# A change to a kernel

A Trainium2 kernel in Tile. Each change is traced through the code before it is run; then its result is given, and at the end why.

## The inputs

From the reference program:

~~~python
D_MODEL = 1024
BATCH = 1
SEQ = 256
DEPTH = 1
DEC_BATCH = 1
DEC_SEQ = 32
PAST_LEN = 256
CHUNK = 64
A_HEADS = 4
A_HEAD_DIM = 256
A_WIDTH = A_HEADS * A_HEAD_DIM
B_HEADS = 8
B_HEAD_DIM = 128
B_WIDTH = B_HEADS * B_HEAD_DIM
IDX_HEADS = 8
IDX_DIM = 64
TOPK_MAX = 256
Q_BLOCK = 16
N_BUCKETS = 32
MAX_DISTANCE = 128
LN_EPS = 1e-5
HEAD_NORM_EPS = 1e-6
DN_ALPHA = (2 * DEPTH) ** 0.25
DN_BETA = (8 * DEPTH) ** -0.25
COL_SIZES = (A_WIDTH, A_WIDTH, A_WIDTH, A_WIDTH, A_WIDTH, A_HEADS, A_HEADS,
             B_WIDTH, B_WIDTH, B_WIDTH, B_WIDTH, IDX_HEADS * IDX_DIM, IDX_DIM, IDX_HEADS,
             D_MODEL, D_MODEL)
IN_COLS = sum(COL_SIZES)
kernel_name = 'hybrid_mlstm_dsa_stream_step'
_drawn_inputs = setup_inputs
def setup_inputs(seed: int = 0) -> dict:
    key = jax.random.key(seed)
    ks = jax.random.split(key, 20)
    nrm = lambda i, shape: jax.random.normal(ks[i], shape, jnp.float32)
    return {
        'x_prompt': nrm(0, (BATCH, SEQ, D_MODEL)),
        'x_sample': nrm(1, (DEC_BATCH, DEC_SEQ, D_MODEL)),
        'cache_k': nrm(2, (DEC_BATCH, PAST_LEN, B_HEADS, B_HEAD_DIM)),
        'cache_v': nrm(3, (DEC_BATCH, PAST_LEN, B_HEADS, B_HEAD_DIM)),
        'cache_idx_k': nrm(4, (DEC_BATCH, PAST_LEN, IDX_DIM)),
        'state_C': nrm(5, (DEC_BATCH, A_HEADS, A_HEAD_DIM, A_HEAD_DIM)) * 0.1,
        'state_n': nrm(6, (DEC_BATCH, A_HEADS, A_HEAD_DIM)) * 0.5,
        'state_m': nrm(7, (DEC_BATCH, A_HEADS)),
        'w_in': nrm(8, (D_MODEL, IN_COLS)) * (D_MODEL ** -0.5),
        'b_gates': jnp.concatenate([0.1 * nrm(9, (A_HEADS,)),
                                    jnp.linspace(3.0, 6.0, A_HEADS, dtype=jnp.float32) + 0.01 * nrm(10, (A_HEADS,))]),
        'a_norm_g': 1.0 + 0.01 * nrm(11, (A_WIDTH,)),
        'w_out_a': nrm(12, (A_WIDTH, D_MODEL)) * (A_WIDTH ** -0.5) * DN_BETA,
        'w_out_b': nrm(13, (B_WIDTH, D_MODEL)) * (B_WIDTH ** -0.5) * DN_BETA,
        'w_o': nrm(14, (D_MODEL, D_MODEL)) * (D_MODEL ** -0.5) * DN_BETA,
        'rel_bias': 0.2 * nrm(15, (N_BUCKETS, B_HEADS)),
        'ln_g': 1.0 + 0.01 * nrm(16, (D_MODEL,)),
        'ln_b': 0.01 * nrm(17, (D_MODEL,)),
    }
def setup_inputs(seed=0):
    import zlib
    import numpy as np
    out = dict(_drawn_inputs(seed))
    spreads = {}
    factors = {'cache_k': 4.35,
     'cache_v': 3.473,
     'cache_idx_k': 3.929,
     'a_norm_g': 8.0,
     'w_out_b': 2.891,
     'rel_bias': 8.0,
     'ln_g': 5.714,
     'ln_b': 5.743}
    for name, (base, spread) in spreads.items():
        noise = np.random.default_rng([zlib.crc32(name.encode()), seed]).standard_normal(out[name].shape)
        drawn = base * np.exp(spread * noise) if base else spread * noise
        out[name] = __import__('jax').numpy.asarray(drawn.astype(out[name].dtype))
    for name, factor in factors.items():
        out[name] = (out[name] * factor).astype(out[name].dtype)
    return out
~~~

## The kernel

This version passes the check below. Parts that the changes do not touch are left out, as marked.

~~~python
from collections import defaultdict
from contextlib import ExitStack
import numpy as np
import concourse.bass as bass
import concourse.tile as tile
from concourse import mybir
from concourse._compat import with_exitstack
F32 = mybir.dt.float32
F32R = mybir.dt.float32r
BF = mybir.dt.bfloat16
AF = mybir.ActivationFunctionType
OP = mybir.AluOpType
# ... lines 13 to 15 left out
D = 1024
TP = 256
TS = 32
T = TP + TS
KT = D // 128
AH, AD = 4, 256
# ... lines 22 to 27 stand in the diff
HEAD_EPS = 1e-6
NREL = 576
REL0 = 287
MASK = -1e30
NOT_ADMISSIBLE = -3.0e38
TAKEN = -3.39e38
TAKEN_LIMIT = -3.2e38
SIZES = [("qa", 1024), ("ka", 1024), ("va", 1024), ("oa", 1024), ("za", 1024), ("ia", 4), ("fa", 4),
         ("qb", 1024), ("kb", 1024), ("vb", 1024), ("zb", 1024), ("qi", 512), ("ki", 64), ("wi", 8),
         ("ga", 1024), ("gb", 1024)]
START = {}
# ... lines 39 to 59 left out
ORDER = tile_order()
NT = len(ORDER)
POS = {t: i for i, t in enumerate(ORDER)}
def ap_of(t, offset, dims):
    return bass.AP(tensor=t.tensor, offset=t.offset + offset, ap=dims)
@with_exitstack
def body(ctx, tc, a, o):
    nc = tc.nc
    pe, act, dve, pool, sp = nc.tensor, nc.scalar, nc.vector, nc.gpsimd, nc.sync
    P = ctx.enter_context(tc.tile_pool(name="keep", bufs=1))
# ... lines 70 to 72 left out
    def sb(name, shape, dt=F32, tag=None, bufs=1):
        return P.tile(shape, dt, name=name, tag=tag or name, bufs=bufs)
    def bank(name, n=512):
        return ps.tile([128, 512], F32, name=name, tag="side", bufs=6)
    jobs = defaultdict(list)
    procs = []
    def at(slot, fn, *args):
        jobs[slot].append((fn, args))
    def start(slot, gen):
        at(slot, procs.append, gen)
    store, lazy = {}, {}
# ... lines 84 to 156 stand in the diff
        pe.matmul(pa[:8, :512], lhsT=relb, rhs=oneh[:, :512], start=True, stop=True)
        pb = bank("rb1")
# ... lines 159 to 180 stand in the diff
    gnat = sb("gnat", [128, 2, 3, 4])
# ... lines 182 to 196 stand in the diff
        store["ig"], store["z"] = ig, z
        act.activation(ig, p[64:68, :T], AF.Identity, bias=small[:, 0:1])
        act.activation(z, p[96:100, :T], AF.Identity, bias=small[:, 1:2])
        start(cur[0] + 1, gates())
        start(cur[0] + 1, index_weights())
        at(cur[0] + 3, lambda: sp.dma_start(o["idx_k"], kiT[0:64]))
    def index_weights():
        sm = store["sm"]
        p = bank("wn_p")
# ... lines 206 to 213 left out
        for i in range(4):
            dve.tensor_copy(ws[32 * i:32 * i + 32], wn[:TS, 2, 2 * i:2 * i + 2])
    def gates():
        ig, z = store["ig"], store["z"]
        t = [store["gt"][:, 2 + i] for i in range(4)]
        ones = store["gt"][:, 6]
        dve.memset(ones, 1.0)
        dve.scalar_tensor_tensor(t[0], z, -1.0, z, op0=OP.mult, op1=OP.max)
        yield
# ... lines 223 to 229 stand in the diff
        dve.tensor_scalar(t[2], t[1], 1.0 / 17.0, None, op0=OP.mult)
        for k in range(7, 0, -1):
            dve.scalar_tensor_tensor(t[2], t[2], 1.0 / (2 * k + 1), t[1], op0=OP.add, op1=OP.mult)
            if k % 3 == 0:
                yield
        dve.scalar_tensor_tensor(t[2], t[2], 1.0, t[0], op0=OP.add, op1=OP.mult)
# ... lines 236 to 238 left out
        dve.scalar_tensor_tensor(lf, t[2], -2.0, t[0], op0=OP.mult, op1=OP.add)
# ... lines 240 to 257 left out
        wst = sb("wsr", [4, T], tag="sg", bufs=3)
        act.activation(emn, m, AF.Exp, scale=-1.0)
# ... lines 260 to 268 left out
        for q, src in enumerate((g, emn, wst)):
# ... lines 270 to 273 left out
            pe.transpose(p[:TS, c:c + 4], src[:, TP:T], ident[:4, :4])
        dve.tensor_copy(gnat, p[:, 0:24].rearrange("p (a b c) -> p a b c", a=2, b=3))
        for h in range(AH):
            dve.tensor_copy(gns[32 * h:32 * h + 32], p[:TS, 24 + h:36:4])
        yield
        pb = bank("dec_p")
        pe.matmul(pb[:, 0:4], lhsT=ones[:, :128], rhs=dg, start=True, stop=True)
        for h in range(AH):
            pe.matmul(pb[:, 4 + 32 * h:36 + 32 * h], lhsT=sel[:, h], rhs=ums, start=True, stop=True)
# ... lines 283 to 304 stand in the diff
        srel = [sb(f"srel{i}", [128, T], tag="ba", bufs=2) for i in range(2)]
        for par in range(2):
            q = bank(f"ixs{par}")
# ... lines 308 to 357 stand in the diff
        for i in range(4):
            dve.tensor_scalar(mks[32 * i:32 * i + 32], accs, TAKEN_LIMIT, MASK, op0=OP.is_gt, op1=OP.mult)
        yield
        for h in range(0, 8, 2):
            dve.tensor_tensor(bm[:, h:h + 2], bm[:, h:h + 2], mk[:, None, :].to_broadcast([128, 2, 384]), OP.add)
# ... lines 363 to 368 stand in the diff
    cv = sb("cv", [128, 2, D], tag="cv")
    obT = qbT
# ... lines 371 to 378 stand in the diff
        for b in range(2):
            pe.transpose(p[:, 128 * b:128 * b + 128], vt[:, 128 * b:128 * b + 128], ident)
# ... lines 381 to 390 stand in the diff
            pe.matmul(q[32 * i:32 * i + 32, 0:256], lhsT=qbT[:, h, TP:T], rhs=lazy["ckT"][:, h], start=True, stop=True)
            pe.matmul(q[32 * i:32 * i + 32, 256:T], lhsT=qbT[:, h, TP:T], rhs=kbT[:, h, TP:T], start=True, stop=True)
        lg = sb(f"lgs{g}", [128, 384], tag="lg", bufs=3)[:, :T]
        st = sb(f"sts{g}", [128, 4], tag="st", bufs=3)
        dve.scalar_tensor_tensor(lg, q[:, :T], scale, bms[:, g], op0=OP.mult, op1=OP.add)
        dve.tensor_reduce(st[:, 0:1], lg, axis=AX.X, op=OP.max, negate=True)
        act.activation(lg, lg, AF.Exp, bias=st[:, 0:1], accum_out=st[:, 2:3])
        dve.reciprocal(st[:, 1:2], st[:, 2:3])
        dve.tensor_scalar(lg, lg, st[:, 1:2], None, op0=OP.mult)
        yield
        yield
        p = bank(f"aspt{g}")
        for b in range(2):
            pe.transpose(p[:, 128 * b:128 * b + 128], lg[:, 128 * b:128 * b + 128], ident)
# ... lines 405 to 421 stand in the diff
        for i, s in enumerate(parts):
            act.activation(lg[:, s], lg[:, s], AF.Exp, bias=st[:, i:i + 1], accum_out=st[:, 4 + i:5 + i])
        yield
        dve.reciprocal(st[:, 2:4], st[:, 4:6])
        for i, s in enumerate(parts):
# ... lines 427 to 435 stand in the diff
        q = bank(f"av{h}")
        pe.matmul(q[:, 0:256], lhsT=vn[:, 0, c], rhs=pt[:, 0:256], start=True, stop=False)
        pe.matmul(q[:, 128:256], lhsT=vn[:, 1, c], rhs=pt[:, 256:384], start=False, stop=True)
        i = 32 * (h % 4)
        pt = psT[h // 4]
        pe.matmul(q[:, 256:T], lhsT=cv[:, 0, c], rhs=pt[:, i:i + 32], start=True, stop=False)
        pe.matmul(q[:, 256:T], lhsT=cv[:, 1, c], rhs=pt[:, 128 + i:160 + i], start=False, stop=False)
        pe.matmul(q[:, 256:T], lhsT=vn[:TS, 2, c], rhs=pt[:TS, 256 + i:288 + i], start=False, stop=True)
# ... lines 444 to 454 stand in the diff
        for c, n, l, r in ((0, 256, slice(0, 128), slice(0, 256)), (256, 128, slice(128, 256), slice(128, 256))):
            for kd in range(2):
                pe.matmul(s[:, c:c + n], lhsT=kaT[:, 2 * h + kd, l], rhs=qaT[:, 2 * h + kd, r],
                          start=(kd == 0), stop=(kd == 1))
        sw = sb(f"sw{h}", [128, 384], tag="sw", bufs=2)
        dve.tensor_tensor(sw, s[:, 0:384], wmat[:, h], OP.mult)
        yield
        swh = sb(f"swh{h}", [128, 384], F32R, tag="lg", bufs=3)
# ... lines 463 to 493 stand in the diff
            first, last = sb_ == 0, sb_ == lb
            c = slice(c, c + 128)
            pe.matmul(num[lb][:, :258], lhsT=swh[:, c], rhs=v1h[:, sb_], start=first, stop=False)
            pe.matmul(num[lb][:, :258], lhsT=swh[:, c], rhs=v1l[:, sb_], start=False, stop=False)
# ... lines 498 to 515 stand in the diff
            c = slice(128 * vb, 128 * vb + 128)
            for b in range(2):
                pe.transpose(p[:, 128 * b:128 * b + 128], hn[:, b, c], ident)
            ba = sb(f"ba{h}{vb}", [128, TP], tag="ba", bufs=2)
            j = 2 * h + vb
# ... lines 521 to 526 stand in the diff
            lazy["bal"] = sb("bal", [128, 8, T], F32R, tag="a6")
        return lazy["bah"], lazy["bal"]
    def head_norm(h, num, emn, **kw):
        n = len(num)
        bs = sb(f"bs{h}", [128, n, 6], tag="bs", bufs=2)
        ag = sb(f"ag{h}", [128, n, 2], tag="ag", bufs=2)
        dd = sb(f"dd{h}", [128, n, 2], tag="dd", bufs=2)
        hn = sb(f"hn{h}", [128, n, 256], **kw)
# ... lines 535 to 544 left out
        for b in range(n):
            dve.tensor_scalar(hn[:, b], num[b][:, 0:256], ag[:, b, 0:1], dd[:, b, 1:2],
                              op0=OP.subtract, op1=OP.mult)
        return hn
    def mlstm_sample():
        stC = lazy["stC"]
        q3 = qaT[:, :, TP:T]
        s = bank("ss")
        for h in range(AH):
# ... lines 554 to 562 stand in the diff
        for h in range(AH):
            r = slice(32 * h, 32 * h + 32)
            dve.tensor_tensor(sw[r, r], s[r, 0:TS], wms[r], OP.mult)
        qs = sb("qs", [128, 8, TS])
        for h in range(AH):
            dve.tensor_tensor(qs[:, 2 * h:2 * h + 2], q3[:, 2 * h:2 * h + 2],
                              qscale[:, h:h + 1, :].to_broadcast([128, 2, TS]), OP.mult)
# ... lines 570 to 585 stand in the diff
            for h in range(AH):
                pe.matmul(num[32 * h:32 * h + 32, :257], lhsT=qs[:, 2 * h + kd], rhs=stC[:, h, kd],
# ... lines 588 to 606 stand in the diff
        bah, bal = branch_a()
        p = bank("hts")
        for vb in range(2):
            pe.transpose(p[:, 128 * vb:128 * vb + 128], hn[:, 0, 128 * vb:128 * vb + 128], ident)
        ba = sb("bas", [128, 2, 4, TS], tag="ba", bufs=2)
        for vb in range(2):
            dve.tensor_tensor(ba[:, vb], p[:, 128 * vb:128 * vb + 128].rearrange("p (h t) -> p h t", h=4),
                              GT[:, vb:8:2, TP:T], OP.mult)
            act.copy(bah[:, vb:8:2, TP:T], ba[:, vb])
            dve.tensor_tensor(bal[:, vb:8:2, TP:T], ba[:, vb], bah[:, vb:8:2, TP:T].bitcast(F32), OP.subtract)
    mhalf = sb("mhalf", [128, 3])
    at(20, lambda: dve.memset(mhalf, -0.5))
    tmp_sig = {}
    def evac(t, p):
        n, j = ORDER[t]
        q = p[:, :T]
# ... lines 623 to 631 stand in the diff
                at(t + 3, lambda: sp.dma_start(o["k"], kbT))
# ... lines 633 to 648 stand in the diff
                lazy["bbl"] = sb("bbl", [128, 8, T], F32R, tag="a2")
            sg = sb(f"sg{t}", [128, T], tag="sg", bufs=3)
            act.activation(sg, q, AF.Sigmoid)
            dve.tensor_tensor(sg, q, sg, OP.mult)
            dve.tensor_tensor(sg, sg, obT[:, j], OP.mult)
            act.copy(lazy["bbh"][:, j], sg)
            dve.tensor_tensor(lazy["bbl"][:, j], sg, lazy["bbh"][:, j].bitcast(F32), OP.subtract)
        elif n == "oa":
# ... lines 657 to 672 left out
        elif n == "wa":
# ... lines 674 to 676 left out
            sg = tmp_sig["ga", j]
            dve.tensor_tensor(sg, q, sg, OP.mult)
            dve.tensor_tensor(sg, sg, lazy["mB"][:, j], OP.add)
            act.copy(lazy["mxh"][:, j], sg)
            dve.tensor_tensor(lazy["mxl"][:, j], sg, lazy["mxh"][:, j].bitcast(F32), OP.subtract)
        elif n == "wo":
# ... lines 683 to 689 stand in the diff
        if n == "wb":
            return lazy["bbh"], lazy["bbl"]
        if n == "wa":
            return lazy["bah"], lazy["bal"]
# ... lines 694 to 705 stand in the diff
            pe.matmul(p[:, :T], lhsT=wl[:, c], rhs=h[:, k], start=False, stop=(k == KT - 1))
# ... lines 707 to 723 stand in the diff
        for b in range(2):
# ... lines 725 to 751 stand in the diff
    for h in range(BH):
# ... lines 753 to 793 stand in the diff
    rel = np.arange(NREL) - REL0
    n = np.abs(rel)
    bucket = np.where(n < 8, n, 8 + sum((n >= c).astype(np.int64) for c in (12, 16, 23, 32, 46, 64, 91)))
    bucket = bucket + np.where(rel > 0, 16, 0)
    onehot = np.zeros((32, NREL), np.float32)
    onehot[bucket, np.arange(NREL)] = 1.0
    return cst, sel, onehot
def pack_weights(w_in, w_out_a, w_out_b, w_o):
    w = np.zeros((128, NT, KT, 128), np.float32)
    for t, (n, j) in enumerate(ORDER):
# ... lines 804 to 809 left out
        if n in START:
            src, c = w_in, START[n] + 128 * j
        else:
            src, c = {"wa": w_out_a, "wb": w_out_b, "wo": w_o}[n], 128 * j
        w[:, t] = src[:, c:c + 128].reshape(KT, 128, 128).transpose(1, 0, 2)
    return w.reshape(128, NT, KT * 128)
def kernel(x_prompt, x_sample, cache_k, cache_v, cache_idx_k, state_C, state_n, state_m,
# ... lines 817 to 822 left out
    cst, sel, onehot = constants()
# ... lines 824 to 859 left out
    cs = r["C_sample"].transpose(1, 2, 0, 3).reshape(4, 256, 257)
# ... lines 861 to 864 left out
~~~

## The check

Each version is built for the chip and then run in the instruction-level simulator with its race detector on. The run must end, and the outputs must be finite and agree with the reference within bounds. A version can fail by a data race, a semaphore race, a deadlock, NaN or inf, wrong values, a read of memory that it has not written, or a refusal by the build. The simulator fills memory that was never written with NaN and refuses most reads of bytes that still belong to an earlier tile. Tile gives a tile its slot at its first write; tiles of one tag take their slots in the order in which the code first writes them, while other ready work may be reordered; a deadlock over slots is found when the kernel is built.

## Change 1, to the kernel above

~~~diff
--- before.py
+++ after.py
@@ -22,6 +22,8 @@
 BH, BD = 8, 128
 IH, ID = 8, 64
 CHUNK = 64
+WARM = 12
+MID = 3
 PAST = 256
 ALPHA = 2.0 ** 0.25
 LN_EPS = 1e-5
@@ -84,73 +86,81 @@
     stage = {}
     split = {}
     loaded = set()
+    def parts(t):
+        n = 2 if t < 2 else 1
+        f = KT * 128 // n
+        return [slice(c * f, (c + 1) * f) for c in range(n)]
     def load_tile(t):
         if t >= NT or t in loaded:
             return
         loaded.add(t)
-        w = sb(f"wst{t}", [128, KT * 128], tag="wst", bufs=5)
-        n = 2 if t == 0 else 1
-        f = KT * 128 // n
-        for c in range(n):
-            sp.dma_start(w[:, c * f:(c + 1) * f], a["w"][:, t, c * f:(c + 1) * f])
-        stage[t] = w
+        stage[t] = sb(f"wst{t}", [128, KT * 128], tag="wst", bufs=4)
+        for s in parts(t):
+            load_part(t, s)
+    def load_part(t, s):
+        sp.dma_start(stage[t][:, s], a["w"][:, t, s])
     def split_tile(t):
         if t >= NT:
             return
         load_tile(t)
-        w = stage.pop(t)
-        wh = sb(f"wh{t}", [128, KT * 128], F32R, tag="wh", bufs=3)
-        wl = sb(f"wl{t}", [128, KT * 128], F32R, tag="wl", bufs=3)
-        n = 2 if t == 0 else 1
-        f = KT * 128 // n
-        for c in range(n):
-            s = slice(c * f, (c + 1) * f)
-            act.copy(wh[:, s], w[:, s])
-            dve.tensor_tensor(wl[:, s], w[:, s], wh[:, s].bitcast(F32), OP.subtract)
-        split[t] = (wh, wl)
+        for s in parts(t):
+            split_part(t, s)
+    def split_part(t, s):
+        if t not in split:
+            split[t] = (sb(f"wh{t}", [128, KT * 128], F32R, tag="wh", bufs=4),
+                        sb(f"wl{t}", [128, KT * 128], F32R, tag="wl", bufs=4))
+        w, (wh, wl) = stage[t], split[t]
+        act.copy(wh[:, s], w[:, s])
+        dve.tensor_tensor(wl[:, s], w[:, s], wh[:, s].bitcast(F32), OP.subtract)
     xst = sb("xst", [128, KT, T], tag="a4")
     xh = sb("xh", [128, KT, T], F32R)
     xl = sb("xl", [128, KT, T], F32R)
+    warm = sb("warm", [128, 256], BF)
+    pool.memset(warm, 0.0)
+    wp = bank("warm_p")
+    for _ in range(WARM):
+        pe.matmul(wp[:, :256], lhsT=warm[:, :128], rhs=warm, start=True, stop=True)
+    early = sb("early", [128, 2064], tag="v1l")
+    sel = early[:4, 0:512].rearrange("p (h c) -> p h c", h=4)
+    bms = early[:, 512:1088].rearrange("p (g t) -> p g t", g=2)
+    kiT = early[:, 1088:1376]
+    cki = early[:, 1376:1632]
+    early2 = sb("early2", [128, 2 * NREL], tag="vaT")
+    oneh = early2[:32, 0:NREL]
+    rtab = early2[:8, NREL:]
+    stage[0] = sb("wst0", [128, KT * 128], tag="wst", bufs=4)
+    loaded.add(0)
     for c in range(4):
         s = slice(2 * c, 2 * c + 2)
         sp.dma_start(xst[:, s], a["x"][:, s])
-        if c == 0:
-            load_tile(0)
+        if c < 2:
+            load_part(0, parts(0)[c])
     load_tile(1)
-    load_tile(2)
-    cst = sb("cst", [128, 320])
+    relb = sb("relb", [32, 8])
+    sp.dma_start(relb, a["rel_bias"])
+    sp.dma_start(oneh, a["onehot"])
+    cst = sb("cst", [128, 192])
     sp.dma_start(cst, a["cst"])
-    ident = cst[:, 0:128]
-    stack = cst[:, 288:320]
-    sel = sb("sel", [4, 4, 128])
-    sp.dma_start(sel, a["sel"])
+    ident, smask, stack = cst[:, 0:128], cst[:, 128:160], cst[:, 160:192]
     small = sb("small", [4, 3])
     sp.dma_start(small, a["small"])
-    relb = sb("relb", [32, 8])
-    sp.dma_start(relb, a["rel_bias"])
-    oneh = sb("oneh", [32, NREL], tag="v1", bufs=2)
-    sp.dma_start(oneh, a["onehot"])
+    load_tile(2)
+    sp.dma_start(sel, a["sel"])
+    for c in range(2):
+        sp.dma_start(cki[64 * c:64 * c + 64], a["cache_idx_k"])
     load_tile(3)
     ang = sb("ang", [128, 8])
     sp.dma_start(ang, a["a_norm_g"])
-    cki = sb("cki", [128, PAST], tag="oc", bufs=3)
-    for c in range(2):
-        sp.dma_start(cki[64 * c:64 * c + 64], a["cache_idx_k"])
     for c in range(4):
         s = slice(2 * c, 2 * c + 2)
         act.copy(xh[:, s], xst[:, s])
+        if c < 2:
+            f = parts(0)[c]
+            split_part(0, f)
         dve.tensor_tensor(xl[:, s], xst[:, s], xh[:, s].bitcast(F32), OP.subtract)
-        if c == 0:
-            split_tile(0)
     split_tile(1)
-    identb = sb("identb", [128, 128], BF)
-    maskb = sb("maskb", [128, 128], BF)
-    def consts():
-        dve.tensor_copy(identb, ident)
-        dve.tensor_copy(maskb, cst[:, 128:256])
-    at(1, consts)
     def bias_table():
-        r = sb("rtab", [8, NREL], tag="v1", bufs=2)
+        r = rtab
         scr = dr.tile([8, 128, 384], F32, name="rscr")
         scs = dr.tile([8, TS, 320], F32, name="rscs")
         pa = bank("rb0")
@@ -159,22 +169,21 @@
         pe.matmul(pb[:8, :64], lhsT=relb, rhs=oneh[:, 512:], start=True, stop=True)
         act.copy(r[:, :512], pa[:8, :512])
         act.copy(r[:, 512:], pb[:8, :64])
-        yield
+        while cur[0] < 8:
+            yield
         sp.dma_start(scr, r[:, None, REL0 - 255:REL0 + 129].to_broadcast([8, 128, 384]))
         sp.dma_start(scs, r[:, None, 0:320].to_broadcast([8, TS, 320]))
         yield
         yield
         bm = sb("bm", [128, 8, 384], tag="a5")
-        bms = sb("bms", [128, 2, T])
-        store["bm"], store["bms"] = bm, bms
-        sp.dma_start(bm[:, :, 128:384], ap_of(scr, 127, [[383, 128], [128 * 384, 8], [1, 256]]))
+        store["bm"] = bm
+        sp.dma_start(bm[:, :, 0:256], ap_of(scr, 127, [[383, 128], [128 * 384, 8], [1, 256]]))
         for i in range(4):
             sp.dma_start(bms[32 * i:32 * i + 32],
                          ap_of(scs, i * TS * 320 + 31, [[319, TS], [4 * TS * 320, 2], [1, T]]))
         yield
-        pool.tensor_copy(bm[:, :, 0:128], bm[:, :, 256:384])
-    start(2, bias_table())
-    kiT = sb("kiT", [128, T])
+        pool.tensor_copy(bm[:, :, 256:384], bm[:, :, 128:256])
+    start(1, bias_table())
     wn = sb("wn", [128, 3, 8])
     ws = sb("ws", [128, 2])
     u = sb("u", [4, T])
@@ -182,15 +191,25 @@
     gns = sb("gns", [128, 3])
     wms = sb("wms", [128, TS])
     ums = sb("ums", [4, TS])
+    us = sb("us", [64, TP], F32R, tag="ba", bufs=2)
+    sels = sb("sels", [64, 4, 128], F32R, tag="kw", bufs=2)
+    def selectors():
+        pool.memset(us.bitcast(F32), 0.0)
+        pool.memset(sels.bitcast(F32), 0.0)
+        for c in (0, 32):
+            act.copy(sels[c:c + 4], sel)
+    at(6, selectors)
     decb = sb("decb", [128, 4])
     qscale = sb("qscale", [128, 4, TS])
     wmat = sb("wmat", [128, 4, 384])
     def evac_small(p):
-        sm = sb("sm", [128, T], tag="kw", bufs=2)
+        sm = early[:, 1632:1920]
         store["sm"] = sm
         act.copy(sm, p[:, :T])
         act.copy(kiT[0:64], p[0:64, :T])
         act.copy(kiT[64:128], p[0:64, :T])
+        act.copy(kih, kiT[:, :TP])
+        dve.tensor_tensor(kil, kiT[:, :TP], kih.bitcast(F32), OP.subtract)
         gt = sb("gt", [4, 7, T], tag="stC")
         ig, z = gt[:, 0], gt[:, 1]
         store["gt"] = gt
@@ -223,7 +242,9 @@
         act.activation(t[1], t[0], AF.Exp, scale=-1.0)
         yield
         dve.tensor_scalar(t[0], t[1], 2.0, None, op0=OP.add)
+        yield
         dve.reciprocal(t[0], t[0])
+        yield
         dve.tensor_mul(t[0], t[0], t[1])
         yield
         dve.tensor_mul(t[1], t[0], t[0])
@@ -283,22 +304,33 @@
         dve.tensor_copy(decb, pb[:, 0:4])
         act.activation(qscale, pb[:, 4:132].rearrange("p (h t) -> p h t", h=4), AF.Exp)
         yield
+        act.copy(us[0:4], u[:, :TP])
+        dve.tensor_tensor(us[32:36], u[:, :TP], us[0:4].bitcast(F32), OP.subtract)
         w = bank("wsp")
         for h in range(AH):
             pe.matmul(w[32 * h:32 * h + 32, 0:TS], lhsT=sel[:, h, 0:TS], rhs=u[:, TP:T], start=True, stop=True)
-        dve.tensor_tensor(wms, w[:, 0:TS], cst[:, 256:288], OP.add)
+        dve.tensor_tensor(wms, w[:, 0:TS], smask, OP.add)
         yield
         act.activation(wms, wms, AF.Exp, bias=gns[:, 0:1])
         for h in range(AH):
             w = bank(f"w{h}")
-            pe.matmul(w[:, 0:256], lhsT=sel[:, h], rhs=u[:, 0:256], start=True, stop=False)
-            pe.matmul(w[:, 0:128], lhsT=identb, rhs=maskb, start=False, stop=True)
-            pe.matmul(w[:, 256:384], lhsT=sel[:, h], rhs=u[:, 128:256], start=True, stop=False)
-            pe.matmul(w[:, 256:384], lhsT=identb, rhs=maskb, start=False, stop=True)
+            pe.matmul(w[:, 0:256], lhsT=sels[:, h], rhs=us, start=True, stop=True)
             act.activation(wmat[:, h, 0:256], w[:, 0:256], AF.Exp, bias=gnat[:, 0, 0, h:h + 1])
-            act.activation(wmat[:, h, 256:384], w[:, 256:384], AF.Exp, bias=gnat[:, 1, 0, h:h + 1])
-            yield
-    qiT = [sb(f"qiT{i}", [128, 2, T], tag="hn", bufs=2) for i in range(2)]
+            act.activation(wmat[:, h, 256:384], w[:, 128:256], AF.Exp, bias=gnat[:, 1, 0, h:h + 1])
+            for c in (0, 256):
+                pool.affine_select(wmat[:, h, c:c + 128], wmat[:, h, c:c + 128], pattern=[[1, 128]], base=0,
+                                   channel_multiplier=-1, compare_op=OP.is_ge, fill=0.0)
+            yield
+    qst = sb("qst", [128, IH, TP], F32R, tag="cv")
+    qis = sb("qis", [128, 4, TS])
+    kih = sb("kih", [128, TP], F32R, tag="hn", bufs=2)
+    kil = sb("kil", [128, TP], F32R, tag="hn", bufs=2)
+    def evac_qi(j, p):
+        act.copy(qis[:, j], p[:, TP:T])
+        for e in range(2):
+            own, other, h = slice(64 * e, 64 * e + 64), slice(64 - 64 * e, 128 - 64 * e), 2 * j + e
+            act.copy(qst[own, h], p[own, :TP])
+            dve.tensor_tensor(qst[other, h], p[own, :TP], qst[own, h].bitcast(F32), OP.subtract)
     def index():
         acc = sb("acc", [128, 384], tag="sw", bufs=2)
         accs = sb("accs", [TS, T], tag="sw", bufs=2)
@@ -308,50 +340,49 @@
             base = 64 * par
             for i in range(4):
                 h = 2 * i + par
-                lhs = qiT[i // 2][base:base + 64, i % 2, TP:T]
+                lhs = qis[base:base + 64, i]
                 pe.matmul(q[32 * i:32 * i + 32, 0:256], lhsT=lhs, rhs=cki[base:base + 64], start=True, stop=True)
                 pe.matmul(q[32 * i:32 * i + 32, 256:T], lhsT=lhs, rhs=kiT[base:base + 64, TP:T], start=True, stop=True)
             dve.tensor_scalar(srel[par], q[:, :T], 0.0, ws[:, par:par + 1], op0=OP.max, op1=OP.mult)
             yield
+        dve.tensor_tensor(srel[0], srel[0], srel[1], OP.add)
         for j in range(IH // 2):
             p = [bank(f"ix{j}{e}") for e in range(2)]
-            for q, k, n in ((slice(0, 128), 0, 128), (slice(128, 256), 128, 256)):
-                for e in range(2):
-                    base = 64 * e
-                    pe.matmul(p[e][:, k:k + n], lhsT=qiT[j // 2][base:base + 64, j % 2, q],
-                              rhs=kiT[base:base + 64, 0:n], start=True, stop=True)
+            for e in range(2):
+                h, own = 2 * j + e, slice(64 * e, 64 * e + 64)
+                for c, q in ((0, slice(128, 256)), (256, slice(0, 128))):
+                    pe.matmul(p[e][:, c:c + 256], lhsT=qst[:, h, q], rhs=kih, start=True, stop=False)
+                    pe.matmul(p[e][:, c:c + 256], lhsT=qst[own, h, q], rhs=kil[own], start=False, stop=True)
             for e in range(2):
                 h = 2 * j + e
                 r = sb(f"r{h}", [128, 384], tag="lg", bufs=3)
                 act.activation(r, p[e][:, :384], AF.Relu)
                 w0, w1 = wn[:, 0, h:h + 1], wn[:, 1, h:h + 1]
-                if h == 0:
-                    dve.tensor_scalar(acc[:, 0:128], r[:, 0:128], w0, None, op0=OP.mult)
-                    dve.tensor_scalar(acc[:, 128:384], r[:, 128:384], w1, None, op0=OP.mult)
-                else:
-                    dve.scalar_tensor_tensor(acc[:, 0:128], r[:, 0:128], w0, acc[:, 0:128],
-                                             op0=OP.mult, op1=OP.add)
-                    dve.scalar_tensor_tensor(acc[:, 128:384], r[:, 128:384], w1, acc[:, 128:384],
-                                             op0=OP.mult, op1=OP.add)
+                for c, w in ((slice(0, 256), w1), (slice(256, 384), w0)):
+                    if h == 0:
+                        dve.tensor_scalar(acc[:, c], r[:, c], w, None, op0=OP.mult)
+                    else:
+                        dve.scalar_tensor_tensor(acc[:, c], r[:, c], w, acc[:, c], op0=OP.mult, op1=OP.add)
             yield
             if j == 0:
                 p = bank("ixsum")
-                for par in range(2):
-                    pe.matmul(p[:TS, :T], lhsT=stack, rhs=srel[par], start=(par == 0), stop=(par == 1))
+                pe.matmul(p[:TS, :T], lhsT=stack, rhs=srel[0], start=True, stop=True)
                 act.copy(accs, p[:TS, :T])
             yield
-        dve.memset(acc[0:64, 64:128], NOT_ADMISSIBLE)
-        dve.memset(acc[0:64, 128 + 192:384], NOT_ADMISSIBLE)
+        dve.memset(acc[0:64, 256 + 64:384], NOT_ADMISSIBLE)
+        dve.memset(acc[0:64, 192:256], NOT_ADMISSIBLE)
         top = sb("top", [128, 3, 8])
         for r in range(9):
-            for i, (w, rows) in enumerate(((acc[:, 0:128], 128), (acc[:, 128:384], 128), (accs, TS))):
+            if r % 2:
+                yield
+            for i, (w, rows) in enumerate(((acc[:, 256:384], 128), (acc[:, 0:256], 128), (accs, TS))):
                 if r == 8 and i < 2:
                     continue
                 tt = top[:rows, i]
                 dve.max(tt, w)
                 dve.match_replace(w, tt, w, TAKEN)
             yield
-        bm, bms = store["bm"], store["bms"]
+        bm = store["bm"]
         mk = sb("mk", [128, 384], tag="lg", bufs=3)
         mks = srel[0]
         dve.tensor_scalar(mk, acc, TAKEN_LIMIT, MASK, op0=OP.is_gt, op1=OP.mult)
@@ -363,6 +394,7 @@
             if h % 4 == 0:
                 yield
         dve.tensor_tensor(bms, bms, mks[:, None, :].to_broadcast([128, 2, T]), OP.add)
+        store["masked"] = True
     qbT = sb("qbT", [128, 8, T], tag="a1")
     kbT = sb("kbT", [128, 8, T], tag="a2")
     vn = sb("vn", [128, 3, D], tag="a6")
@@ -371,8 +403,8 @@
     def load_cache_k():
         lazy["ckT"] = sb("ckT", [128, 8, PAST], tag="a4")
         sp.dma_start(lazy["ckT"], a["cache_k"])
-    at(3, load_cache_k)
-    at(5, lambda: sp.dma_start(cv, a["cache_v"]))
+    at(18, load_cache_k)
+    at(22, lambda: sp.dma_start(cv, a["cache_v"]))
     scale = float(np.float32(BD ** -0.5))
     def vb_natural(h, vt):
         p = bank(f"vbn{h}")
@@ -381,10 +413,11 @@
         pe.transpose(p[:TS, 256:384], vt[:, TP:T], ident)
         c = slice(128 * h, 128 * h + 128)
         act.copy(vn[:, 0:2, c], p[:, 0:256].rearrange("p (b c) -> p b c", b=2))
-        dve.tensor_copy(vn[:TS, 2, c], p[:TS, 256:384])
+        act.copy(vn[:TS, 2, c], p[:TS, 256:384])
     psT = {}
     def attn_sample(g):
-        bms = store["bms"]
+        while "masked" not in store:
+            yield
         q = bank(f"as{g}")
         for i in range(4):
             h = 4 * g + i
@@ -405,17 +438,19 @@
         pe.transpose(p[:TS, 256:384], lg[:, 256:T], ident)
         pt = sb(f"pst{g}", [128, 384], tag="kw", bufs=2)
         act.copy(pt[:, 0:256], p[:, 0:256])
-        dve.tensor_copy(pt[:TS, 256:384], p[:TS, 256:384])
+        act.copy(pt[:TS, 256:384], p[:TS, 256:384])
         psT[g] = pt
     def attn(h):
+        while "masked" not in store or h // 4 not in psT:
+            yield
         bm = store["bm"]
         q = bank(f"al{h}")
-        pe.matmul(q[:, 0:128], lhsT=qbT[:, h, 0:128], rhs=kbT[:, h, 0:128], start=True, stop=True)
-        pe.matmul(q[:, 128:384], lhsT=qbT[:, h, 128:256], rhs=kbT[:, h, 0:256], start=True, stop=True)
+        pe.matmul(q[:, 256:384], lhsT=qbT[:, h, 0:128], rhs=kbT[:, h, 0:128], start=True, stop=True)
+        pe.matmul(q[:, 0:256], lhsT=qbT[:, h, 128:256], rhs=kbT[:, h, 0:256], start=True, stop=True)
         lg = sb(f"lg{h}", [128, 384], tag="lg", bufs=3)
         st = sb(f"st{h}", [128, 8], tag="st", bufs=3)
         dve.scalar_tensor_tensor(lg, q[:, :384], scale, bm[:, h], op0=OP.mult, op1=OP.add)
-        parts = (slice(0, 128), slice(128, 384))
+        parts = (slice(0, 256), slice(256, 384))
         for i, s in enumerate(parts):
             dve.tensor_reduce(st[:, i:i + 1], lg[:, s], axis=AX.X, op=OP.max, negate=True)
         yield
@@ -427,9 +462,9 @@
             dve.tensor_scalar(lg[:, s], lg[:, s], st[:, 2 + i:3 + i], None, op0=OP.mult)
         yield
         p = bank(f"apt{h}")
-        for i in range(3):
-            pe.transpose(p[:, 128 * i:128 * i + 128], lg[:, 128 * i:128 * i + 128], ident)
-        pt = sb(f"pt{h}", [128, 384], tag="v1", bufs=2)
+        for i, c in enumerate((256, 0, 128)):
+            pe.transpose(p[:, 128 * i:128 * i + 128], lg[:, c:c + 128], ident)
+        pt = sb(f"pt{h}", [128, 384], tag="sw", bufs=2)
         act.copy(pt, p[:, :384])
         yield
         c = slice(128 * h, 128 * h + 128)
@@ -444,11 +479,16 @@
         act.copy(obT[:, h], q[:, :T])
     qaT = sb("qaT", [128, 8, T], tag="a3")
     kaT = sb("kaT", [128, 8, T])
-    vaT = sb("vaT", [128, 8, T])
-    def load_state():
+    def load_states():
         lazy["stC"] = sb("stC", [128, 4, 2, 257])
         sp.dma_start(lazy["stC"], a["state_C"])
-    at(30, load_state)
+    def load_state():
+        lazy["v1h"] = sb("v1h", [128, AH, 2, 258], F32R, tag="cv")
+        lazy["v1l"] = sb("v1l", [128, AH, 2, 258], F32R, tag="v1l")
+        pool.memset(lazy["v1h"][:, :, :, 256:258].bitcast(F32), 1.0)
+        pool.memset(lazy["v1l"][:, :, :, 256:258].bitcast(F32), 0.0)
+    at(POS["zb", 7], load_state)
+    at(POS["qa", 6], load_states)
     def mlstm(h):
         GT = lazy["GT"]
         s = bank(f"s{h}")
@@ -463,31 +503,16 @@
         swl = sb(f"swl{h}", [128, 384], F32R, tag="lg", bufs=3)
         act.copy(swh, sw)
         dve.tensor_tensor(swl, sw, swh.bitcast(F32), OP.subtract)
-        v1h = sb(f"v1h{h}", [128, 2, 258], F32R, tag="v1", bufs=2)
-        v1l = sb(f"v1l{h}", [128, 2, 258], F32R, tag="v1", bufs=2)
-        pool.memset(v1h.bitcast(F32)[:, :, 256:258], 1.0)
-        pool.memset(v1l.bitcast(F32)[:, :, 256:258], 0.0)
+        v1h, v1l = lazy["v1h"][:, h], lazy["v1l"][:, h]
         p = bank(f"vt{h}")
         for kd in range(2):
             for b in range(2):
                 pe.transpose(p[:, 256 * b + 128 * kd:256 * b + 128 * kd + 128],
-                             vaT[:, 2 * h + kd, 128 * b:128 * b + 128], ident)
+                             lazy["vaT"][:, 2 * h + kd, 128 * b:128 * b + 128], ident)
         pv = p.rearrange("p (b c) -> p b c", b=2)
         act.copy(v1h[:, :, 0:256], pv)
         dve.tensor_tensor(v1l[:, :, 0:256], pv, v1h[:, :, 0:256].bitcast(F32), OP.subtract)
         yield
-        kwh = sb(f"kwh{h}", [128, 2, 256], F32R, tag="kw", bufs=2)
-        kwl = sb(f"kwl{h}", [128, 2, 256], F32R, tag="kw", bufs=2)
-        p = bank(f"kt{h}")
-        for kd in range(2):
-            for b in range(2):
-                pe.transpose(p[:, 256 * b + 128 * kd:256 * b + 128 * kd + 128],
-                             kaT[:, 2 * h + kd, 128 * b:128 * b + 128], ident)
-        for b in range(2):
-            k = slice(256 * b, 256 * b + 256)
-            act.activation(kwh[:, b], p[:, k], AF.Identity, scale=gnat[:, b, 2, h:h + 1])
-            dve.scalar_tensor_tensor(kwl[:, b], p[:, k], gnat[:, b, 2, h:h + 1], kwh[:, b].bitcast(F32),
-                                     op0=OP.mult, op1=OP.subtract)
         yield
         num = [bank(f"n{h}{b}") for b in range(2)]
         for lb, c, sb_ in ((0, 0, 0), (1, 128, 0), (1, 256, 1)):
@@ -498,18 +523,8 @@
             pe.matmul(num[lb][:, :258], lhsT=swl[:, c], rhs=v1h[:, sb_], start=False, stop=last)
         hn = head_norm(h, num, gnat[:, :, 1, h], tag="hn", bufs=2)
         yield
-        for kd in range(2):
-            p = bank(f"c{h}{kd}")
-            k = slice(128 * kd, 128 * kd + 128)
-            for b in range(2):
-                pe.matmul(p[:, :258], lhsT=kwh[:, b, k], rhs=v1h[:, b], start=(b == 0), stop=False)
-                pe.matmul(p[:, :258], lhsT=kwh[:, b, k], rhs=v1l[:, b], start=False, stop=False)
-                pe.matmul(p[:, :258], lhsT=kwl[:, b, k], rhs=v1h[:, b], start=False, stop=(b == 1))
-            oc = sb(f"oc{h}{kd}", [128, 257], tag="oc", bufs=3)
-            act.copy(oc, p[:, :257])
-            at(cur[0] + 2, lambda kd=kd, oc=oc: sp.dma_start(o["C_prompt"][:, h, kd], oc))
-        yield
-        yield
+        while "state_done" not in store or cur[0] <= POS["za", 2 * h + 1] + 1:
+            yield
         bah, bal = branch_a()
         for vb in range(2):
             p = bank(f"ht{h}{vb}")
@@ -521,6 +536,34 @@
             dve.tensor_tensor(ba, p[:, :TP], GT[:, j, :TP], OP.mult)
             act.copy(bah[:, j, :TP], ba)
             dve.tensor_tensor(bal[:, j, :TP], ba, bah[:, j, :TP].bitcast(F32), OP.subtract)
+    def k_weighted(h):
+        if h == 0:
+            lazy["kwh"] = sb("kwh", [128, AH, 2, 256], F32R, tag="a1")
+            lazy["kwl"] = sb("kwl", [128, AH, 2, 256], F32R, tag="a3")
+        kwh, kwl = lazy["kwh"][:, h], lazy["kwl"][:, h]
+        p = bank(f"kt{h}")
+        for kd in range(2):
+            for b in range(2):
+                pe.transpose(p[:, 256 * b + 128 * kd:256 * b + 128 * kd + 128],
+                             kaT[:, 2 * h + kd, 128 * b:128 * b + 128], ident)
+        for b in range(2):
+            k = slice(256 * b, 256 * b + 256)
+            act.activation(kwh[:, b], p[:, k], AF.Identity, scale=gnat[:, b, 2, h:h + 1])
+            dve.scalar_tensor_tensor(kwl[:, b], p[:, k], gnat[:, b, 2, h:h + 1], kwh[:, b].bitcast(F32),
+                                     op0=OP.mult, op1=OP.subtract)
+    def state_prompt(h):
+        kwh, kwl, v1h, v1l = (lazy[n][:, h] for n in ("kwh", "kwl", "v1h", "v1l"))
+        if h == 0:
+            lazy["oc"] = sb("oc_all", [128, AH, 2, 257], tag="a6")
+        oc = lazy["oc"][:, h]
+        for kd in range(2):
+            p = bank(f"c{h}{kd}")
+            k = slice(128 * kd, 128 * kd + 128)
+            for b in range(2):
+                pe.matmul(p[:, :258], lhsT=kwh[:, b, k], rhs=v1h[:, b], start=(b == 0), stop=False)
+                pe.matmul(p[:, :258], lhsT=kwh[:, b, k], rhs=v1l[:, b], start=False, stop=False)
+                pe.matmul(p[:, :258], lhsT=kwl[:, b, k], rhs=v1h[:, b], start=False, stop=(b == 1))
+            act.copy(oc[:, kd], p[:, :257])
     def branch_a():
         if "bah" not in lazy:
             lazy["bah"] = sb("bah", [128, 8, T], F32R, tag="a1")
@@ -554,9 +597,9 @@
             for kd in range(2):
                 pe.matmul(s[32 * h:32 * h + 32, 0:TS], lhsT=kaT[:, 2 * h + kd, TP:T], rhs=q3[:, 2 * h + kd],
                           start=(kd == 0), stop=(kd == 1))
-        tails = [sb(f"tail{i}", [128, 2, 4, TS], tag=f"tail{i}") for i in range(2)]
+        tails = [sb(f"tail{i}", [128, 2, 4, TS], tag="ba", bufs=2) for i in range(2)]
         for kd in range(2):
-            pool.tensor_copy(tails[0][:, kd], vaT[:, kd:8:2, TP:T])
+            pool.tensor_copy(tails[0][:, kd], lazy["vaT"][:, kd:8:2, TP:T])
             pool.tensor_copy(tails[1][:, kd], kaT[:, kd:8:2, TP:T])
         sw = sb("sws", [128, 128], tag="sw", bufs=2)
         dve.memset(sw, 0.0)
@@ -570,16 +613,29 @@
         yield
         p = bank("vks")
         v1 = sb("v1s", [128, 258])
-        kw = sb("kws", [128, 256])
         dve.memset(v1[:, 256:258], 1.0)
         for kd in range(2):
             for i, src in enumerate(tails):
                 c = 256 * i + 128 * kd
                 pe.transpose(p[:, c:c + 128], src[:, kd].rearrange("p h t -> p (h t)"), ident)
         act.copy(v1[:, 0:256], p[:, 0:256])
-        dve.tensor_scalar(kw, p[:, 256:512], gns[:, 2:3], None, op0=OP.mult)
-        yield
-        yield
+        kw = sb("kws", [128, 258], tag="sw", bufs=2)
+        dve.tensor_scalar(kw[:, 0:256], p[:, 256:512], gns[:, 2:3], None, op0=OP.mult)
+        yield
+        stk = sb("stk", [96, 2, AH, 258], F32R, tag="a6")
+        cst_k, cst_v = stk[:, 0, :, 0:256], stk[:, 1]
+        hi = [sb(f"hi{i}", [128, 258], F32R, tag="kw", bufs=2) for i in range(2)]
+        for i, (src, n) in enumerate(((kw, 256), (v1, 258))):
+            act.copy(hi[i][:, :n], src[:, :n])
+            for h in range(AH):
+                r = slice(32 * h, 32 * h + 32)
+                dst = stk[:, i, h, :n]
+                lo, hh = ((64, (0, 32)), (32, (0, 64)))[i]
+                dve.tensor_tensor(dst[lo:lo + 32], src[r, :n], hi[i][r, :n].bitcast(F32), OP.subtract)
+                for c in hh:
+                    act.copy(dst[c:c + 32], src[r, :n])
+                if h % 2:
+                    yield
         num = bank("ns")
         pe.matmul(num[:, :257], lhsT=sw, rhs=v1[:, :257], start=True, stop=False)
         for kd in range(2):
@@ -588,19 +644,16 @@
                           start=False, stop=(kd == 1))
         hn = head_norm("s", [num], gns[:, 1:2])
         yield
-        for kd in range(2):
-            k = slice(128 * kd, 128 * kd + 128)
-            ps_ = [bank(f"cs{h}{kd}") for h in range(AH)]
-            for h in range(AH):
-                r = slice(32 * h, 32 * h + 32)
-                pe.matmul(ps_[h][:, :257], lhsT=kw[r, k], rhs=v1[r, :257], start=True, stop=True)
-            for h in range(AH):
-                oc = sb(f"ocs{h}{kd}", [128, 257], tag="oc", bufs=3)
-                dve.scalar_tensor_tensor(oc, stC[:, h, kd], decb[:, h:h + 1], ps_[h][:, :257],
+        for h in range(AH):
+            k, v = cst_k[:, h], cst_v[:, h]
+            for kd in range(2):
+                p = bank(f"cs{h}{kd}")
+                pe.matmul(p[:, :258], lhsT=k[:, 128 * kd:128 * kd + 128], rhs=v, start=True, stop=True)
+                dve.scalar_tensor_tensor(stC[:, h, kd], stC[:, h, kd], decb[:, h:h + 1], p[:, :257],
                                          op0=OP.mult, op1=OP.add)
-                at(cur[0] + 2, lambda h=h, kd=kd, oc=oc: sp.dma_start(o["C_sample"][:, h, kd], oc))
-            yield
-            yield
+            yield
+        store["state_done"] = True
+        at(cur[0] + 2, lambda: sp.dma_start(o["C_sample"], stC))
         while cur[0] <= POS["za", 7] + 1:
             yield
         GT = lazy["GT"]
@@ -623,9 +676,9 @@
         if n == "sm":
             evac_small(p)
         elif n == "qi":
-            dve.tensor_copy(qiT[j // 2][:, j % 2], q)
+            evac_qi(j, p)
         elif n == "qb":
-            dve.tensor_copy(qbT[:, j], q)
+            act.copy(qbT[:, j], q)
         elif n == "kb":
             act.copy(kbT[:, j], q)
             if j == BH - 1:
@@ -633,16 +686,18 @@
         elif n == "vb":
             vt = sb(f"vt_{j}", [128, T], tag="sg", bufs=3)
             act.copy(vt, q)
-            at(t + 2, vb_natural, j, vt)
+            at(t + 1, vb_natural, j, vt)
             if j == BH - 1:
                 at(t + 5, lambda: sp.dma_start(o["v"][0:TP].rearrange("(b p) c -> p b c", p=128), vn[:, 0:2]))
                 at(t + 5, lambda: sp.dma_start(o["v"][TP:T], vn[:TS, 2]))
         elif n == "qa":
-            dve.tensor_copy(qaT[:, j], q)
+            act.copy(qaT[:, j], q)
         elif n == "ka":
             act.mul(kaT[:, j], q, AD ** -0.5)
         elif n == "va":
-            dve.tensor_copy(vaT[:, j], q)
+            if j == 0:
+                lazy["vaT"] = sb("vaT", [128, 8, T], tag="vaT")
+            act.copy(lazy["vaT"][:, j], q)
         elif n == "zb":
             if j == 0:
                 lazy["bbh"] = sb("bbh", [128, 8, T], F32R, tag="a4")
@@ -683,7 +738,7 @@
             yt = sb(f"yt{j}", [128, T], tag="sg", bufs=3)
             act.copy(yt, q)
             if j < 7:
-                at(t + 2, y_natural, j, yt)
+                at(t + 1, y_natural, j, yt)
             else:
                 y_natural(j, yt)
     def moving(n):
@@ -694,12 +749,14 @@
         if n == "wo":
             return lazy["mxh"], lazy["mxl"]
         return xh, xl
-    def product(t):
+    def product(t, side):
         n, j = ORDER[t]
         h, l = moving(n)
         wh, wl = split.pop(t)
         p = ps.tile([128, 512], F32, name=f"pj{t}", tag="proj", bufs=2)
         for k in range(KT):
+            if k == MID:
+                side()
             c = slice(128 * k, 128 * k + 128)
             pe.matmul(p[:, :T], lhsT=wh[:, c], rhs=h[:, k], start=(k == 0), stop=False)
             pe.matmul(p[:, :T], lhsT=wh[:, c], rhs=l[:, k], start=False, stop=False)
@@ -707,17 +764,21 @@
         return p
     def load_tail():
         lazy["xn"] = sb("xn", [128, 2, D], tag="vaT")
-        lazy["z"] = sb("z_", [128, 2, D], tag="cv")
         xz = sb("xz", [TS, 2, D], tag="stC")
         lazy["xs"], lazy["zs"] = xz[:, 0], xz[:, 1]
-        gb = sb("lngb", [128, 2, D], tag="kaT")
-        lazy["g"], lazy["b"] = gb[:, 0], gb[:, 1]
         lazy["bst"] = sb("bst", [128, 3, 8, 6], tag="sg", bufs=3)
+        lazy["mv"] = sb("mv", [128, 3, 2])
+        pool.memset(lazy["mv"], 1.0)
         sp.dma_start(lazy["xn"], a["x_nat"][0:TP].rearrange("(b p) c -> p b c", p=128))
         sp.dma_start(lazy["xs"], a["x_nat"][TP:T])
+    def load_affine():
+        lazy["z"] = sb("z_", [128, 2, D], tag="xl")
+        gb = sb("lngb", [128, 2, D], tag="xh")
+        lazy["g"], lazy["b"] = gb[:, 0], gb[:, 1]
         sp.dma_start(lazy["g"], ap_of(a["ln_g"], 0, [[0, 128], [1, D]]))
         sp.dma_start(lazy["b"], ap_of(a["ln_b"], 0, [[0, 128], [1, D]]))
-    at(95, load_tail)
+    at(POS["ga", 3], load_tail)
+    at(POS["wo", 0], load_affine)
     def y_natural(j, yt):
         p = bank(f"y{j}")
         c = slice(128 * j, 128 * j + 128)
@@ -725,27 +786,43 @@
             pe.transpose(p[:, 128 * b:128 * b + 128], yt[:, 128 * b:128 * b + 128], ident)
         pe.transpose(p[:TS, 256:384], yt[:, TP:T], ident)
         z, zs = lazy["z"], lazy["zs"]
+        dve.scalar_tensor_tensor(zs[:, c], lazy["xs"][:, c], ALPHA, p[:TS, 256:384], op0=OP.mult, op1=OP.add)
         dve.scalar_tensor_tensor(z[:, :, c], lazy["xn"][:, :, c], ALPHA,
                                  p[:, 0:256].rearrange("p (b c) -> p b c", b=2), op0=OP.mult, op1=OP.add)
-        dve.scalar_tensor_tensor(zs[:, c], lazy["xs"][:, c], ALPHA, p[:TS, 256:384], op0=OP.mult, op1=OP.add)
         bst = lazy["bst"]
+        dve.bn_stats(bst[:TS, 2, j], zs[:, c])
         for b in range(2):
             dve.bn_stats(bst[:, b, j], z[:, b, c])
-        dve.bn_stats(bst[:TS, 2, j], zs[:, c])
     def finish():
-        z, zs, bst = lazy["z"], lazy["zs"], lazy["bst"]
-        mv = sb("mv", [128, 3, 2])
+        z, zs, bst, mv = lazy["z"], lazy["zs"], lazy["bst"], lazy["mv"]
+        g, be = lazy["g"], lazy["b"]
         rs = sb("rs", [128, 3])
-        for b in range(3):
+        nb = sb("nb", [TS, 1])
+        for b in (2, 0, 1):
             r = 128 if b < 2 else TS
-            zz = z[:, b] if b < 2 else zs
             dve.bn_aggr(mv[:r, b], bst[:r, b].rearrange("p a b -> p (a b)"))
-            dve.tensor_scalar(mv[:r, b, 1:2], mv[:r, b, 1:2], LN_EPS, None, op0=OP.add)
-            pool.tensor_tensor(rs[:r, b:b + 1], mv[:r, b, 1:2], mhalf[:r, 0:1], OP.pow)
-            dve.scalar_tensor_tensor(zz, zz, mv[:r, b, 0:1], lazy["g"][:r], op0=OP.subtract, op1=OP.mult)
-            dve.scalar_tensor_tensor(zz, zz, rs[:r, b:b + 1], lazy["b"][:r], op0=OP.mult, op1=OP.add)
-            sp.dma_start(o["y"][128 * b:128 * b + r], zz)
-    start(POS["qi", 3] + 3, index())
+        dve.tensor_scalar(mv[:, :, 1], mv[:, :, 1], LN_EPS, None, op0=OP.add)
+        pool.tensor_tensor(rs, mv[:, :, 1], mhalf, OP.pow)
+        dve.scalar_tensor_tensor(z[:, 0], z[:, 0], mv[:, 0, 0:1], g, op0=OP.subtract, op1=OP.mult)
+        dve.scalar_tensor_tensor(nb, mv[:TS, 2, 0:1], -1.0, rs[:TS, 2:3], op0=OP.mult, op1=OP.mult)
+        for h in range(2):
+            state_prompt(h)
+        sp.dma_start(o["C_prompt"][:, 0:2], lazy["oc"][:, 0:2])
+        act.activation(zs, zs, AF.Identity, bias=nb, scale=rs[:TS, 2:3])
+        pool.tensor_mul(zs[:, :512], zs[:, :512], g[:TS, :512])
+        pool.tensor_add(zs[:, :512], zs[:, :512], be[:TS, :512])
+        dve.scalar_tensor_tensor(z[:, 0], z[:, 0], rs[:, 0:1], be, op0=OP.mult, op1=OP.add)
+        dve.scalar_tensor_tensor(z[:, 1], z[:, 1], mv[:, 1, 0:1], g, op0=OP.subtract, op1=OP.mult)
+        dve.scalar_tensor_tensor(z[:, 1], z[:, 1], rs[:, 1:2], be, op0=OP.mult, op1=OP.add)
+        dve.tensor_mul(zs[:, 512:], zs[:, 512:], g[:TS, 512:])
+        dve.tensor_add(zs[:, 512:], zs[:, 512:], be[:TS, 512:])
+        for h in range(2, AH):
+            state_prompt(h)
+        sp.dma_start(o["y"][0:128], z[:, 0])
+        sp.dma_start(o["C_prompt"][:, 2:4], lazy["oc"][:, 2:4])
+        sp.dma_start(o["y"][128:256], z[:, 1])
+        sp.dma_start(o["y"][TP:T], zs)
+    start(POS["qi", 3] + 2, index())
     s0 = POS["vb", 7] + 4
     start(s0 - 2, attn_sample(0))
     start(s0 + 9, attn_sample(1))
@@ -753,41 +830,40 @@
         start(s0 + 2 + (5 * h) // 2, attn(h))
     for h in range(AH):
         start(POS["za", 2 * h + 1] - 2, mlstm(h))
-    start(POS["oa", 0], mlstm_sample())
+    start(POS["zb", 4], mlstm_sample())
+    for h in range(AH):
+        at(POS["wo", 1] + h, k_weighted, h)
     cur = [0]
-    prev = None
-    for t in range(NT):
-        cur[0] = t
-        load_tile(t + 4)
-        if prev is not None:
-            evac(t - 1, prev)
-        for fn, args in jobs.pop(t, []):
+    def side():
+        for fn, args in jobs.pop(cur[0], []):
             fn(*args)
         for g in list(procs):
             if next(g, StopIteration) is StopIteration:
                 procs.remove(g)
-        prev = product(t)
-        split_tile(t + 2)
+    prev = None
+    for t in range(NT):
+        cur[0] = t
+        for i in range(4, t + 7):
+            load_tile(i)
+        if prev is not None:
+            evac(t - 1, prev)
+        if t > 0:
+            split_tile(t + 3)
+        prev = product(t, side)
+        if t == 0:
+            split_tile(2)
+            split_tile(3)
     cur[0] = NT
-    t = NT
-    while jobs or procs:
-        cur[0] = t
-        for fn, args in jobs.pop(t, []):
-            fn(*args)
-        for g in list(procs):
-            if next(g, StopIteration) is StopIteration:
-                procs.remove(g)
-        t += 1
+    assert not procs and not jobs, (procs, jobs)
     evac(NT - 1, prev)
     finish()
 def constants():
-    cst = np.zeros((128, 320), np.float32)
+    cst = np.zeros((128, 192), np.float32)
     i = np.arange(128)
     cst[i, i] = 1.0
     s, l = np.meshgrid(i, i, indexing="ij")
-    cst[:, 128:256] = np.where(s > l, MASK, 0.0)
-    cst[:, 256:288] = np.tile(np.where(s > l, MASK, 0.0)[:TS, :TS], (4, 1))
-    cst[i, 288 + i % 32] = 1.0
+    cst[:, 128:160] = np.tile(np.where(s > l, MASK, 0.0)[:TS, :TS], (4, 1))
+    cst[i, 160 + i % 32] = 1.0
     sel = np.zeros((4, 4, 128), np.float32)
     for h in range(4):
         sel[h, h] = 1.0
~~~

### Trace

1. The hunks in order.
   - Constants: `WARM`, `MID` added.
   - Loading: `wst` goes from 5 to 4 slots and `wh`/`wl` from 3 to 4; loads and splits go by `parts(t)`.
   - Start: warm-up matmuls into a `side` bank. `early` (tag `v1l`) holds sel, bms, kiT, cki and later sm; `early2` (tag `vaT`) holds oneh and rtab. `cst` narrows to 192.
   - Bias: `bm` column blocks swapped; the DMA waits for slot 8.
   - Gates: `us` (tag `ba`, bufs 2) and `sels` (tag `kw`) first written at slot 6; mask by `affine_select`; two more yields.
   - Index: `qst` (tag `cv`), `qis`, `kih`/`kil` (tag `hn`); srel pre-added; acc layout swapped; four more yields.
   - Attention: waits on `"masked"`, blocks swapped, `pt` on tag `sw`, cache loads at 18 and 22.
   - mLSTM: v1h/v1l whole tensors, kwh/kwl on a1/a3, prompt state in `finish`, sample state through `stk`, tails on `ba`.
   - Tail: affine loads on xl/xh, finish rewritten, drain loop replaced by an assert. Main loop: `side()` inside `product` at k == 3.

2. Early views. `early` has 2064 columns: sel 0:512, bms 512:1088, kiT 1088:1376, cki 1376:1632, sm 1632:1920. They are disjoint. `early2` has 1152 columns: oneh 0:576 and rtab 576:1152. `v1l` needs 4*2*258 = 2064 columns, the same width. `cst` uses 128 + 32 + 32 = 192, and `constants()` writes the same offsets.

3. Weights. For t = 0, `load_part(0, parts(0)[c])` runs for c = 0, 1 and `split_part` covers both parts. Tile 1 is split before the loop, tiles 2 and 3 after product 0, then t + 3. At t = 1, `split_tile(4)` takes a fourth `wh` buffer after that of tile 0, which product 0 has read. `load_tile` up to t + 6 takes slots whose readers, the splits, come earlier or in the same iteration: at t = 1 `wst7` follows `wst3`, already split at t = 0, while `wst4` to `wst7` are four tiles. Closed.

4. The mask. `affine_select` keeps `-p + i >= 0`, that is l ≥ s, on columns 0:128 and 256:384, the two diagonal blocks. The exponential is now taken unmasked, so can it overflow? For s > l the extra exponent is the sum of at most 127 values of -log sigmoid at a bias of 3 or more, around 10. It is finite, and the fill removes it. GpSimd reads SBUF only here.

5. Index arithmetic. `qst[own]` holds the high part of q and `qst[other]` the low part. `kih` holds the high k in both halves. The 128-row matmul gives qh*kh + ql*kh, and the 64-row one adds qh*kl. The second block of 256 columns ends at 512, inside one bank; the two groups are sequential, so a later `first_mm` does not break an open group. Relu reads 0:384, where 256:384 is query block 0 against keys 0:128. The memsets match: `acc[0:64, 320:384]` and `acc[0:64, 192:256]`.

6. Sample state. Rows 0, 32 and 64 of `stk` give kh*vh, kh*vl and kl*vh: for i = 0 the low part sits at 64, for i = 1 at 32. The subtraction reads `src[r]` and `hi[i][r]`, both from the same start quadrant. Closed.

7. Tag `ba`. It has two slots. `at(6, selectors)` runs `pool.memset(us.bitcast(F32), 0.0)`, the first write of `us`. Its last readers are `pe.matmul(w[:, 0:256], lhsT=sels[:, h], rhs=us, ...)` for h = 0..3, late in `gates`. `srel0` and `srel1` share the tag. Are three tiles alive at once?

8. Timing. `tile_order` is left out, so slots must come from other lines. The passing index has 2 + 8 + 9 + 1 + 2 = 22 yields and starts at qi3 + 3; with no guard it must mask bms before `attn_sample(0)` at vb7 + 2. So vb7 is at least 23 tiles past qi3. An order of sm, four qi, then qb, kb, vb gives qi3 = 4 and vb7 = 28, which fits closely. Attention 7 ends near vb7 + 27 and must precede the evacuation of zb7, so vb7 cannot move much later, and qi3 stays early. The new `while "masked" not in store` also fits: 6 + 26 = 32 is past 30.

9. With that order the index starts at slot 6. `selectors` is queued in the same slot ahead of it, as jobs run before procs. So `us` takes one `ba` slot, `srel0` the other at slot 6, and `srel1` is wanted at slot 7. `srel0` lives until the mask. `gates` starts at slot 2. Its printed yields before the w matmuls: after the first stt, after Exp, two new ones, after `tensor_mul`, two in the k loop, after gns, after qscale, after wsp. That is 10, besides unseen ones, so `us` is read at slot 12 or later.

10. Can `us` simply be read earlier, by reordering, while `srel1` waits? The w matmuls need `side` banks. Slot 8 writes `ix00`, `ix01`; slot 9 writes `ixsum`. Its matmul reads `srel[0]` after the new line `dve.tensor_tensor(srel[0], srel[0], srel[1], OP.add)`, so it needs `srel1`. Banks of tag `side` are first written in code order, and `dec_p`, `wsp`, `w0`..`w3` come after `ixsum`.
    - `srel1` waits for the release of `us`.
    - The release waits for the matmul into `w3`.
    - `w3` is behind `ixsum` in its tag.
    - `ixsum` waits for `srel1`.

    The cycle is closed whenever `ixsum` precedes the w matmuls in code. If sm came after qi instead, `srel0` would be first and `us` second, with `srel1` third, and the same cycle stands.

11. Other tags. `kw`: `sels` is alone once sm has moved to `early`, and pst0 takes the second slot. `cv`: `qst` is last read at about slot 14, before the DMA at 22. `hn`: kih/kil are last read in the index. `sw`: acc and accs are live until the mask, and `pt` follows the guard. `v1l`: bms, last read by `attn_sample(1)`, precedes `load_state` at zb7. `stC`: gt is done long before qa6. These close.

12. Tail. `z_` and `lngb` on xl/xh are written at wo0, when the products read mxh/mxl. In `finish`, mv is preset to 1.0, so `mv[:, :, 1]` reads no unwritten row. `state_prompt` reads kwh/kwl, written at wo1..wo4. Values close.

13. Weighing. Arithmetic, views and tail hold. The fault found is the third live tile on the two-slot tag `ba`, joined to the bank order through `ixsum`. It rests on an order of weight tiles inferred from start slots, which is the remaining doubt; should the gates finish before the index starts, the version would get through. The forecast is a slot deadlock found when the kernel is built.

Verdict before the run: it deadlocks (chance of passing: 36 in 100).

### Result

The version deadlocked.

~~~text
DeadlockException: Deadlock detected!
Tile srel1_426 (needed by I-482, InstTensorScalarPtr from kernel.py::346) is waiting for a slot of tag 'ba' of pool 'keep' (bufs=2); all of that tag's slots are held by srel0_425, us_138.
Tile wst15_561 (needed by I-562, InstDMACopy from kernel.py::101) is waiting for a slot of tag 'wst' of pool 'keep' (bufs=4); all of that tag's slots are held by wst11_364, wst12_401, wst13_452, wst14_498.
If the tiles on a line above must be live at the same time, raise bufs= for their tag or give some of them another tag.
  line 927, in kernel: with tile.TileContext(nc) as tc:
~~~

## Trying a fix

Steps 9 and 10 found this: `srel1_426` is the third live tile on tag `ba` (bufs=2), behind `srel0_425` and `us_138`. The `wst15_561` line, with `wst11_364` to `wst14_498`, is likely a consequence. `us` needs a slot outside the index's tag.

~~~diff
--- before.py
+++ after.py
@@ -192,5 +192,5 @@
     wms = sb("wms", [128, TS])
     ums = sb("ums", [4, TS])
-    us = sb("us", [64, TP], F32R, tag="ba", bufs=2)
+    us = sb("us", [64, TP], F32R)
     sels = sb("sels", [64, 4, 128], F32R, tag="kw", bufs=2)
     def selectors():
~~~

With `us` outside `ba`, `srel0` and `srel1` take its two slots, `ixsum` can run, and the banks of the gates follow. The new slot costs 1024 bytes per partition; the printed changes free about 4 KiB net, so space should hold. `tails` come after the mask. The main risk is a second fault hidden by this one, in the later `kw`, `a6` or `sw` rings, whose timing rests on left-out lines. Chance of passing: 77 in 100.

The patched version passed the check.

The run confirms that a slot for `us` outside `ba` clears the deadlock; the patched version was not run on a chip. It cures the fault, keeps the whole change and costs 1024 bytes per partition. "`us` needs a slot outside the index's tag" is too narrow: a third slot on `ba` would likely do, untried. That `tails` come after the mask rests on left-out lines. No other printed place needs mending.

## Why change 1 failed

The rule comes from the check's text: a tile takes its slot at its first write, and tiles of one tag are first written in code order. Before the change the w matmuls read `u`, which has a tag of its own, so at this point the index had both `ba` slots. The bank link through `ixsum` is not named by the message. No program exists after such a build failure.

The trace in hindsight. Step 10 decided it, on the three live tiles of steps 7 and 9, and these hold. Step 12 has a slip: `load_affine` at wo0 writes only `lngb` by its two DMAs, while `z_` is first written by `y_natural` later; its conclusion stands.

Step 8 inferred the order of weight tiles, because `tile_order` is left out. The message supports it: the numbers of both `srel` tiles fall between those of `wst12`, loaded at t = 6, and `wst13`, loaded at t = 7, and I-482 falls between `wst13` and `wst14`. That gives slots 6 and 7. The doubt of step 13, that the gates might finish before the index starts, is settled. The pass of the patched version, which moves only `us`, agrees with the cause. It does not test the bank link through `ixsum` on its own.

To carry over. When a new tile joins a tag with fixed `bufs`, list the tiles live between its first write and its last read, counting an early memset as the first write. Then check whether that last read must wait, through data, through the order of another tag's tiles or through a manual schedule that fixes an engine's order, for an instruction that needs the next tile of the tag. Standing later in code is not enough by itself where no manual schedule fixes the engine's order, because other ready work may be reordered.
